# A change to a kernel

A Trainium2 kernel in raw Bass. Each change is traced through the code before it is run; then its result is given, and at the end why.

## The inputs

From the reference program:

~~~python
D_MODEL = 2048
BATCH = 1
SEQ = 256
DEPTH = 1
DEC_BATCH = 8
DEC_SEQ = 1
PAST_LEN = 2048
PAGE_SIZE = 128
HEAD_DIM = 128
N_HEADS = D_MODEL // HEAD_DIM
N_HEADS_SB = N_HEADS // 4
N_HEADS_MEM = 4
N_HEADS_DIL = N_HEADS - N_HEADS_SB - N_HEADS_MEM
W_DIL = N_HEADS_DIL * HEAD_DIM
W_SB = N_HEADS_SB * HEAD_DIM
W_MEM = N_HEADS_MEM * HEAD_DIM
PROJ_W = 3 * W_DIL + 3 * W_SB + W_MEM
DIL_PATTERNS = ((128, 1), (512, 4), (2048, 16))
WIN_MAX = max(w for w, _ in DIL_PATTERNS)
N_MEM = 256
D_FF = ((8 * D_MODEL // 3 + 255) // 256) * 256
ROPE_THETA = 10000.0
RMS_EPS = 1e-6
HALF_STEP = 0.5
Q_BLOCK = 128
ATTN_SCALE = HEAD_DIM ** -0.5
SB_BIAS_INIT = -6.0
POOL_NUM, POOL_DEN = 5, 4
kernel_name = 'hymba_dilated_stickbreak_memory_decoder_step'
~~~

The reference program's inputs, by name, type and shape:

~~~text
x_prompt: float32 [1, 256, 2048]
x_sample: float32 [8, 1, 2048]
mem_prompt: float32 [1, 256, 2048]
cache_win_k: float32 [1, 8, 2048, 8, 128]
cache_win_v: float32 [1, 8, 2048, 8, 128]
cache_sb_k: float32 [1, 160, 128, 4, 128]
cache_sb_v: float32 [1, 160, 128, 4, 128]
cache_mem_k: float32 [1, 8, 256, 4, 128]
cache_mem_v: float32 [1, 8, 256, 4, 128]
page_table: int32 [8, 16]
g_ffn1_pre: float32 [1, 2048]
w_ffn1_gu: float32 [1, 2048, 11264]
w_ffn1_down: float32 [1, 5632, 2048]
g_ffn1_post: float32 [1, 2048]
g_mix_pre: float32 [1, 2048]
w_in: float32 [1, 2048, 5120]
sb_bias: float32 [1, 4]
g_mem: float32 [1, 2048]
w_mem_kv: float32 [1, 2048, 1024]
g_out_a: float32 [1, 1024]
g_out_b: float32 [1, 512]
g_out_m: float32 [1, 512]
w_out: float32 [1, 2048, 2048]
g_mix_post: float32 [1, 2048]
g_ffn2_pre: float32 [1, 2048]
w_ffn2_gu: float32 [1, 2048, 11264]
w_ffn2_down: float32 [1, 5632, 2048]
g_ffn2_post: float32 [1, 2048]
~~~

## The kernel

This version passes the check below. Parts that the changes do not touch are left out, as marked.

~~~python
from contextlib import ExitStack
import numpy as np
import concourse.bass as bass
from concourse import mybir
F32 = mybir.dt.float32
F32R = mybir.dt.float32r
I32 = mybir.dt.int32
ACT = mybir.ActivationFunctionType
ALU = mybir.AluOpType
AX = mybir.AxisListType
P = 128
D_MODEL = 2048
SEQ = 256
DEC = 8
TOK = SEQ + DEC
KT = D_MODEL // P
D_FF = 5632
FF_STEPS = D_FF // 512
PAST = 2048
PAGE = 128
PAGES = PAST // PAGE
HD = 128
H_WIN, H_SB, H_MEM = 8, 4, 4
HEADS = H_WIN + H_SB + H_MEM
W_WIN, W_SB, W_MEM = H_WIN * HD, H_SB * HD, H_MEM * HD
N_MEM = 256
SCALE = HD ** -0.5
EPS = 1e-6
FAR = -1e30
RAW_SLOTS = 4
UNIT_SLOTS = 4
AHEAD = 3
CH_FFN1 = 0
CH_MEM = CH_FFN1 + 12 * FF_STEPS
CH_IN = CH_MEM + 8
CH_OUT = CH_IN + 40
CH_FFN2 = CH_OUT + 16
CH_END = CH_FFN2 + 12 * FF_STEPS
G_MEM, G_PRE1, G_POST1, G_PREM, G_OUT, G_POSTM, G_PRE2, G_POST2 = range(0, 128, 16)
IN_GROUPS = [6, 7, 0, 1, 9, 2, 3, 4, 5, 8]
Q_GROUPS = {0: H_WIN, 2: 0, 3: 4, 4: H_WIN + H_SB}
KV_GROUPS = {1: 8, 5: 0, 6: 4, 7: 12, 8: 16, 9: 20}
KB, VA = 8, 12
TURNED_GROUPS = (2, 3, 5, 6)
ADD_AT = (11, 13, 19, 21, 35, 37, 43, 45)
WIN_PARTS = [(1920, 1, 128), (0, 16, 96), (1536, 4, 96)]
TILES_B = PAGES // 2 + 3 + 1
SB_TILES = DEC * PAGES // 2
MEM_TILE = TILES_B - 1
K_SLOTS = 6
V_SLOTS = 10
TILES = DEC * TILES_B
def key_tile(t):
    if t < SB_TILES:
        return divmod(t, PAGES // 2)
    t -= SB_TILES
    return (t, MEM_TILE) if t < DEC else ((t - DEC) // 3, PAGES // 2 + (t - DEC) % 3)
def value_tile(t):
    if t < PAGES // 2:
        return 0, t
    b, r = divmod(t - PAGES // 2, 12)
    if b == DEC - 1:
        return b, PAGES // 2 + r
    return (b + 1, r // 3 * 2 + r % 3) if r % 3 < 2 else (b, PAGES // 2 + r // 3)
def tile_rows(k):
    return WIN_PARTS[k - PAGES // 2][2] if PAGES // 2 <= k < MEM_TILE else P
SUM_ORDER = [(0, 0)] + [(kind, b + 1 - kind) for b in range(DEC - 1) for kind in range(2)] + [(1, DEC - 1)]
def sum_of(t):
    b, k = value_tile(t)
    return SUM_ORDER.index((int(k >= PAGES // 2), b))
def sums_ended(t):
    return [sum_of(t)] if t >= 0 and value_tile(t)[1] in (PAGES // 2 - 1, MEM_TILE) else []
REST = range(TILES * HEADS // (HEADS + 2), TILES)
PICK_AT, ROOTS_AT = TILES - 3, REST[4]
def share(i, part):
    first, last = TILES * i // (HEADS + 2), TILES * (i + 1) // (HEADS + 2)
    at = (first, first + 2, first + 4, last)
    return range(at[part], at[part + 1])
def decoder_step(nc, x_prompt, x_sample, mem_prompt, win_k, win_v, sb_k, sb_v, mem_k, mem_v, page_table,
                 gains, w_gu, w_down, w_in, sb_bias, w_mem_kv, w_out, consts, outs):
    (y_prompt, y_sample, nwk_p, nwv_p, nsk_p, nsv_p, nmk_p, nmv_p, nwk_s, nwv_s, nsk_s, nsv_s) = outs
    with ExitStack() as ctx:
        def sb(name, shape, dt=F32, where=ctx):
            return where.enter_context(nc.sbuf_tensor(name, shape, dt))
        def sem(name):
            return ctx.enter_context(nc.semaphore(name))
# ... lines 87 to 97 left out
        G = sb("G", [P, P])
        ident = sb("ident", [P, P])
        ones = sb("ones", [P, P])
        tri = sb("tri", [P, P])
        cosT = sb("cosT", [P, TOK])
        sinT = sb("sinT", [P, TOK])
        win_count = sb("win_count", [P, 2, SEQ])
        sb_mask = sb("sb_mask", [P, 2, SEQ])
        part_count = sb("part_count", [P, 3])
# ... lines 107 to 180 left out
        ps = [ctx.enter_context(nc.psum_tensor(f"ps{i}", [P, 512], F32)) for i in range(8)]
        x_park = nc.dram_tensor("x_park", (P, KT * TOK), F32, kind="Internal").ap()
# ... lines 183 to 188 left out
        NORMS = ["ffn1", "post1", "mix", "out_a", "out_b", "out_m", "postm", "ffn2", "post2"]
        PREPS = ["mem", "ffn1", "mix", "out", "ffn2"]
# ... lines 191 to 215 left out
        UPDATES = ["mix", "ffn2", "end"]
# ... lines 217 to 219 left out
        k_used = sem("k_used")
        v_weighed, sum_taken, sum_picked = sem("v_weighed"), sem("sum_taken"), sem("sum_picked")
        new_prod, new_score = sem("new_prod"), sem("new_score")
        top_part, top_all, p_arg, p_exp, p_ready, den_done = (
# ... lines 224 to 237 left out
        def nth(name):
            return NORMS.index(name) + 1
        def unit_of(chunk):
            return 2 * chunk
        def raw_unit(c):
            chunk, n = divmod(c, 2)
            beside = CH_IN <= chunk < CH_IN + 8 or CH_OUT <= chunk < CH_OUT + 8
            return raw[:, chunk % RAW_SLOTS, n:4:2] if beside else raw[:, chunk % RAW_SLOTS, 2 * n:2 * n + 2]
        def key_slot(t):
            s = t % K_SLOTS
            return head_space[:, 1024 * s:1024 * s + 1024] if s < 2 else k_cache[:, s - 2]
        def value_slot(t):
            s = t % V_SLOTS
            return v_cache[:, s] if s < V_SLOTS - 3 else late_values[:, s - V_SLOTS + 3]
        def row_slot(n):
            return rows[:, n] if n < 2 else late_rows[:, n - 2]
        def block_bank(g, j):
            return 4 * g + j if g < 2 else (4 * (g - 2) + j) % 6
        def is_sb(h):
            return H_WIN <= h < H_WIN + H_SB
        def per_head(ap, n):
            return ap.rearrange("p (b h) -> p b h", h=n)
        def halves(ap):
            return ap.rearrange("p (b a h) -> p a b h", a=2, h=4)
        def heads_first(ap):
            return ap.rearrange("p h b -> p b h")
        PIECES = [(t, q) for t in range(2) for q in range(4)]
        def row_piece(t, q):
            return out_rows[:, t, 512 * q:512 * q + 512]
        block = ctx.enter_context(nc.Block())
        @block.sync
        def _(sp):
            def load_const(tile, src):
                sp.dma_start(tile, src).then_inc(const_loaded, 16)
            def load_chunk(n, slot, src, first=False):
                if not first:
                    sp.wait_ge(lo_made, 2 * n - 6)
                sp.dma_start(raw[:, slot], src).then_inc(w_loaded[slot], 16)
            def load_pair(n, c, weights, cols, first=False):
                if not first:
                    sp.wait_ge(lo_made, 2 * n - 6)
                src = weights.rearrange("(k p) (g n) -> p g k n", p=P, n=512)[:, cols, 2 * c:2 * c + 2]
                sp.dma_start(raw[:, n % RAW_SLOTS].rearrange("p (g k) n -> p g k n", g=2), src
                             ).then_inc(w_loaded[n % RAW_SLOTS], 16)
            def load_neighbours(n, c, weights, col):
                sp.wait_ge(lo_made, 2 * n - 6)
                src = weights.rearrange("(k p) n -> p k n", p=P)[:, 2 * c:2 * c + 2, 512 * col:512 * col + 1024]
                sp.dma_start(raw[:, n % RAW_SLOTS].rearrange("p (k g) n -> p k (g n)", g=2), src
                             ).then_inc(w_loaded[n % RAW_SLOTS], 16)
            for tile, src in ((gain_rows, gains), (ident, consts["ident"]), (ones, consts["ones"])):
                sp.dma_start(tile[:], src).then_inc(first_loaded, 16)
            sp.dma_start(xs_rows[:], x_sample[:, 0].rearrange("b (k p) -> (b k) p", p=P)).then_inc(rows_loaded, 16)
# ... lines 290 to 292 left out
            for n in range(RAW_SLOTS):
                load_pair(n, n, w_gu[0][0], gate_and_up, first=True)
            for t in range(2):
                sp.dma_start(mem_space[:].rearrange("p k (t n) -> p k t n", t=2)[:, :, t],
# ... lines 297 to 300 left out
            load_const(sinT[:], consts["sin"])
            load_const(win_count[:], consts["win_count"])
            load_const(sb_mask[:], consts["sb_mask"])
            load_const(part_count[:], consts["part_count"])
# ... lines 305 to 308 left out
            def ffn(l, base):
                wgu = w_gu[l][0].rearrange("(k p) n -> p k n", p=P)
                wdn = w_down[l][0].rearrange("(k p) n -> p k n", p=P)
                def gate_up(i, n):
                    for half in range(2):
                        for c in range(4):
                            load_chunk(n + 4 * half + c, c,
                                       wgu[:, 4 * c:4 * c + 4, bass.ds(i * 512 + half * D_FF, 512)])
                def down(i, n):
                    for q in range(4):
                        load_chunk(n + q, q, wdn[:, bass.ds(i * 4, 4), 512 * q:512 * q + 512])
                for c in range(8):
                    if base + c >= RAW_SLOTS:
                        load_pair(base + c, c, w_gu[l][0], gate_and_up)
                for pair in range(0, (FF_STEPS - 1) // 2):
                    i = pair * 2 + 1
                    for a in range(2):
                        gate_up(i + a, i * 12 + (base - 4 + 12 * a))
                        down(i + (a - 1), i * 12 + (base + 4 + 12 * a))
                down(FF_STEPS - 1, base + 12 * FF_STEPS - 4)
# ... lines 329 to 360 left out
            def load_keys(t):
                b, k = key_tile(t)
                if t >= K_SLOTS:
                    sp.wait_ge(k_used, t - K_SLOTS + 1)
                load_tile(b, k, key_slot(t), k_loaded[t % K_SLOTS], sb_k, win_k, mem_k)
# ... lines 366 to 407 left out
        def _(pe):
            def unit(v, slot, rh, rl, k0, bank, width, first, last, done=None, guard=None):
                pe.wait_ge(lo_made, v + 1)
                for j in range(4):
                    if first and guard is not None:
                        guard(j)
                    out = ps[bank[j] if isinstance(bank, list) else bank + j][:, 0:width]
                    for kk in range(2):
                        w_hi = wh[:, slot, kk, P * j:P * j + P]
                        w_lo = wl[:, slot, kk, P * j:P * j + P]
                        pe.matmul(out, w_hi, rh(k0 + kk), start=first and kk == 0, stop=False)
                        pe.matmul(out, w_hi, rl(k0 + kk), start=False, stop=False)
                        mm = pe.matmul(out, w_lo, rh(k0 + kk), start=False, stop=last and kk == 1)
                    if last and j < 3:
                        mm.then_inc(done, 1)
                mm.then_inc(unit_used, 1)
            def group(v, width, bank, done, guard, between=None):
                for c in range(8):
                    if c == 5 and between is not None:
                        between()
                    unit(v + c, c % UNIT_SLOTS, lambda k: xh[:, k, 0:width], lambda k: xl[:, k, 0:width],
                         2 * c, bank, width, c == 0, c == 7, done, guard)
            def two_groups(v, width, banks, done, guard, ready, between, turn=None):
                for c in range(8):
                    pe.wait_ge(ready, 2 * c + 2)
                    for n in range(2):
                        if c == 0 and n == 1 and turn is not None:
                            turn()
                        if c == 7 and n == 1:
                            between()
                        unit(v + 2 * c + n, (2 * c + n) % UNIT_SLOTS, lambda k: xh[:, k, 0:width],
                             lambda k: xl[:, k, 0:width], 2 * c, banks[n], width, c == 0, c == 7, done[n], guard[n])
            def sum_beside(name):
                pe.wait_ge(squared[name], KT)
                pe.matmul(ps[0][:, TOK:512], ones[:], acc[:, 0, 0:512 - TOK], start=True, stop=True,
                          skip_group_check=True)
                pe.matmul(ps[1][:, TOK:2 * TOK + TOK - 512], ones[:], acc[:, 0, 512 - TOK:TOK], start=True, stop=True,
                          skip_group_check=True).then_inc(summed, 1)
            def sum_partitions(name, bank, a=0, width=TOK):
                pe.wait_ge(squared[name], {"out_a": H_WIN, "out_b": H_SB, "out_m": H_MEM}.get(name, KT))
                pe.matmul(ps[bank][:, 0:width], ones[:], acc[:, a, 0:width], start=True, stop=True
                          ).then_inc(summed, 1)
            pe.wait_ge(first_loaded, 16 * 3)
            pe.transpose(ps[7][:, 0:P], gain_rows[:], ident[:]).then_inc(gains_turned, 1)
            for _ in range(14):
                pe.matmul(ps[6][:, 0:P], ones[:], ident[:], start=True, stop=True)
            pe.wait_ge(gains_ready, 1)
            pe.wait_ge(rows_loaded, 48)
# ... lines 456 to 463 left out
            def turn_memory(part):
                pe.wait_ge(mem_scaled, 2)
                pe.wait_ge(g_read[0], 4 * (part + 2) + 4)
                for k in range(4 * part, 4 * part + 4):
                    for t in range(2):
                        mm = pe.transpose(ps[k % 4][:, P * t:P * t + P], mem_space[:, k, P * t:P * t + P], ident[:])
                    mm.then_inc(mem_turned, 1)
            def ffn(l, base, name, guard_g, guard_u, bank_free):
                u0 = unit_of(base)
                def gate_up(s, v):
                    def g_guard(j):
                        pe.wait_ge(g_read[l], (s - 1) * 4 + (j + 1))
                        pe.wait_ge(y_added[l], s * 16 + (j + 1 - 8))
                    def u_guard(j):
                        pe.wait_ge(u_read[l], (s - 1) * 4 + (j + 1))
                        pe.wait_ge(y_added[l], s * 16 + (j + 1 - 4))
                    memory = l == 0 and 2 <= s < 6
                    group(v, TOK, 0, g_done[l], g_guard)
                    group(v + 8, TOK, 4, u_done[l], u_guard, between=(lambda: turn_memory(s - 2)) if memory else None)
                    if memory:
                        pe.wait_ge(mem_turn_read, 4 * (s - 2) + 4)
                def down(i, par, v, end=False):
                    def guard(q, j):
                        if q >= 2:
                            pe.wait_ge(y_added[l], i * 16 + (16 + 4 * (q - 2) + j + 1))
                        elif end:
                            pe.wait_ge(y_added[l], i * 16 + (8 + 4 * q + j + 1))
                        else:
                            pe.wait_ge((g_read[l], u_read[l])[q], i * 4 + (4 + j + 1))
                    pe.wait_ge(hl_made[l], i * 4 + 4)
                    for q in range(4):
                        for c in range(2):
                            unit(v + (2 * q + c), (2 * q + c) % UNIT_SLOTS,
                                 lambda k: hh[:, par, k], lambda k: hl[:, par, k],
                                 2 * c, 4 * (q % 2), TOK, c == 0, c == 1, d_done[l], lambda j: guard(q, j))
                bank_free()
                two_groups(u0, TOK, (0, 4), (g_done[l], u_done[l]), (guard_g, guard_u), xl_ready[name],
                           lambda: sum_beside(name))
                for pair in range(0, (FF_STEPS - 1) // 2):
                    i = pair * 2 + 1
                    for a in range(2):
                        v = i * 24 + (u0 - 8 + 24 * a)
                        gate_up(i + a, v)
                        down(i + (a - 1), a % 2, v + 16)
                down(FF_STEPS - 1, (FF_STEPS - 1) % 2, u0 - 8 + 24 * FF_STEPS, end=True)
            def wait_one(j, s, n):
                if j == 0:
                    pe.wait_ge(s, n)
            ffn(0, CH_FFN1, "ffn1", lambda j: None, lambda j: None, lambda: pe.wait_ge(turn_read, KT + 1))
            u_mem = unit_of(CH_MEM)
            def value_unit(c):
                v, slot = u_mem + 2 * c + 1, (2 * c + 1) % UNIT_SLOTS
                pe.wait_ge(lo_made, v + 1)
                for t in range(2):
# ... lines 518 to 520 left out
                    for kk in range(2):
                        x_hi = xh[:, 2 * c + kk, P * t:P * t + P]
                        x_lo = xl[:, 2 * c + kk, P * t:P * t + P]
                        pe.matmul(out, x_hi, wh[:, slot, kk], start=c == 0 and kk == 0, stop=False)
                        pe.matmul(out, x_hi, wl[:, slot, kk], start=False, stop=False)
                        mm = pe.matmul(out, x_lo, wh[:, slot, kk], start=False, stop=c == 7 and kk == 1)
                    if c == 7 and t == 0:
                        mm.then_inc(memv_done, 1)
                mm.then_inc(unit_used, 1)
# ... lines 530 to 537 left out
            def turn_memory_keys():
                pe.wait_ge(rooted, nth("post1"))
                pe.wait_ge(memk_read, 4)
                for t in range(2):
                    for h in range(H_MEM):
                        mm = pe.transpose(ps[6 + t][:, P * h:P * h + P], memkT[:, h, P * t:P * t + P], ident[:])
                    mm.then_inc(memk_turned, 1)
            u_in = unit_of(CH_IN)
            def in_group(g):
                def free(j):
                    pe.wait_ge(in_read, max(8, 4 * g + j - 5))
                group(g * 8 + u_in, TOK, [block_bank(g, j) for j in range(4)], in_done, free)
            def spread(f):
# ... lines 551 to 563 left out
                for h in range(4):
                    q = qT[:, head + h, SEQ + b:SEQ + b + 1]
                    mm = pe.matmul(ps[bank][:, HD * h:HD * h + HD], q.to_broadcast([P, P]), ident[:], start=True,
                                   stop=True)
                mm.then_inc(q_spread, 1)
            def values_read(j):
                if j < 2:
                    pe.wait_ge(memv_read, j + 1)
                else:
                    pe.wait_ge(mem_rows_made, j - 1)
# ... lines 574 to 582 left out
            for f in range(10, 32):
# ... lines 584 to 596 left out
                if f == 27:
                    pe.wait_ge(new_prod, 2)
                    pe.matmul(ps[4][:, 0:64], ones[:], small[:, 0, 0:64], start=True, stop=True).then_inc(new_score, 1)
                    pe.wait_ge(s_spent, 1)
                    pe.matmul(ps[5][:], tri[:], spent[:], start=True, stop=False, skip_group_check=True)
                    pe.wait_ge(pages_summed, 5)
                    page = DEC * H_SB
                    pe.matmul(ps[5][:, 0:512 - page], ones[:], soft[:, page:512], start=False, stop=True,
                              skip_group_check=True).then_inc(s_rem, 1)
            def add_weights():
                pe.wait_ge(p_ready, 3)
                for c in range(3):
                    pe.matmul(ps[4][:, 64:128], ones[:], zw[:, 2 * c:2 * c + 2].rearrange("p a b h -> p b a h"), start=c == 0, stop=c == 2)
                for c in range(2):
                    mm = pe.matmul(ps[4][:, 128:160], ones[:], zm[:, c], start=c == 0, stop=c == 1)
                mm.then_inc(den_done, 1)
            def score(i):
# ... lines 614 to 616 left out
                if H_WIN <= h < H_WIN + H_SB:
                    for t in range(2):
                        mm = pe.matmul(ps[bank][:, SEQ * t:SEQ * t + SEQ],
                                       kv[:, KB + h - H_WIN, P * t:P * t + P], qT[:, h, 0:SEQ],
                                       start=True, stop=True)
                else:
                    keys = kv[:, h, 0:SEQ] if h < H_WIN else memkT[:, h - H_WIN - H_SB]
                    for t in range(2):
                        mm = pe.matmul(ps[bank][:, SEQ * t:SEQ * t + SEQ], qT[:, h, P * t:P * t + P], keys,
                                       start=True, stop=True)
                mm.then_inc(scored, 1)
            def turn(i):
# ... lines 629 to 632 left out
                if H_WIN <= h < H_WIN + H_SB:
                    out = ps[bank]
                    pe.matmul(out[:, 0:SEQ], tri[:], spent[:, 0:SEQ], start=True, stop=False)
                    pe.matmul(out[:, 0:SEQ], ones[:], spent[:, SEQ:512], start=False, stop=True)
                    mm = pe.matmul(out[:, SEQ:512], tri[:], spent[:, SEQ:512], start=True, stop=True)
                else:
                    for kt in range(2):
                        for qt in range(2):
                            mm = pe.transpose(ps[bank][:, SEQ * kt + P * qt:SEQ * kt + P * qt + P],
                                              sm[:, i % 2, qt, P * kt:P * kt + P], ident[:])
                mm.then_inc(c_made, 1)
            def weigh(i):
                h = i
                if i >= 1:
                    pe.wait_ge(o_read, i)
                pe.wait_ge(pt_made, i + 1)
                for kt in range(2):
                    if h < H_WIN + H_SB:
                        val = v_rows[:, kt, HD * h:HD * h + HD]
                    else:
                        at = HD * (h - H_WIN - H_SB)
                        val = memv[:, kt, at:at + HD]
                    mm = pe.matmul(ps[4][:, 0:SEQ], val, pT[:, i % 2, kt], start=kt == 0, stop=kt == 1)
                mm.then_inc(o_done, 1)
            pe.wait_ge(kv_rows_made, 18)
            score(0)
            score(1)
            def weigh_values(t):
                b, k = value_tile(t)
                n, number = tile_rows(k), sum_of(t)
                pe.wait_ge(v_loaded[t % V_SLOTS], 32 * (t // V_SLOTS + 1))
                if k in (0, PAGES // 2) and number >= 3:
                    pe.wait_ge(sum_taken, number - 2)
                for j in range(2):
                    values = value_slot(t)[0:n, 512 * j:512 * j + 512]
                    if k < PAGES // 2:
                        q, first, last = (2 * k + j) % 4, k < 2, k >= PAGES // 2 - 2
                        by = zsb[:, 2 * k + j].rearrange("p b h -> p (b h)")
                    elif k < MEM_TILE:
                        pe.wait_ge(p_ready, 3)
                        c = k - PAGES // 2
                        q, first, last = j, c == 0, c == 2
                        by = zw[0:n, 2 * c + j].rearrange("p b h -> p (b h)")
                    else:
                        q, first, last = 2 + j, True, True
                        by = zm[:, j].rearrange("p b h -> p (b h)")
                    mm = pe.matmul(ps[5 + number % 3][32 * q:32 * q + 32, :], by, values, start=first, stop=last)
                mm.then_inc(v_weighed, 1)
            def pick_sums(paged):
                pe.wait_ge(sum_taken, 2 * DEC - 2 if paged else 2 * DEC)
                for h in range(HEADS):
                    if is_sb(h) != paged:
                        continue
                    kind = 0 if is_sb(h) else 1 + h // 4 if h < H_WIN else 3
                    at = HD * (h % 4)
                    mm = pe.matmul(ps[6][:, DEC * h:DEC * h + DEC], sums[:, 0 if is_sb(h) else 1, at:at + HD],
                                   pick[:, kind, h % 4:4 * DEC:4], start=True, stop=True)
                mm.then_inc(sum_picked, 1)
            pe.wait_ge(s_weight, 1)
            for i in range(HEADS):
                for part in range(2):
                    for t in share(i, part):
                        weigh_values(t)
                if i == 0:
                    add_weights()
                    pe.wait_ge(banks_open, 1)
                if i >= 1:
                    weigh(i - 1)
                if i + 2 < HEADS:
                    score(i + 2)
                for t in share(i, 2):
                    weigh_values(t)
                turn(i)
            for t in REST:
                weigh_values(t)
                if t == REST[1]:
                    weigh(HEADS - 1)
                if t == ROOTS_AT:
                    for i, name in enumerate(("out_a", "out_b", "out_m")):
                        sum_partitions(name, i, a=i, width=SEQ)
                if t == PICK_AT:
                    pick_sums(True)
            pick_sums(False)
            pe.wait_ge(sample_sq, 3)
            pe.matmul(ps[3][:, 0:3 * DEC], ones[:], acc[:, :, SEQ:TOK], start=True, stop=True).then_inc(sample_summed, 1)
            u_out = unit_of(CH_OUT)
            two_groups(u_out, TOK, (4, 0), (out_done, out_done),
                       (lambda j: wait_one(j, o_read, HEADS), lambda j: wait_one(j, sample_rooted, 3)),
                       xl_ready["out"], lambda: None)
            for g in range(2, 4):
                group(u_out + 8 * g, TOK, 4 * ((g + 1) % 2), out_done,
                      lambda j: pe.wait_ge(out_read, 4 * (g - 2) + j + 1))
            pe.wait_ge(out_read, 12)
            pe.wait_ge(squared["postm"], KT - 4)
            pe.matmul(ps[4][:, 0:TOK], ones[:], acc[:, 0], start=True, stop=False)
            for n in range(4):
                pe.wait_ge(sq_made["postm"], KT - 4 + n + 1)
                mm = pe.matmul(ps[4][:, 0:TOK], ones[:], out_sq[:, n], start=False, stop=n == 3)
            mm.then_inc(summed, 1)
            ffn(1, CH_FFN2, "ffn2", lambda j: wait_one(j, rooted, nth("postm")), lambda j: None, lambda: None)
            def turn_rows(i):
                t, q = PIECES[i % 8]
                source = xT if i < 8 else y
                if i >= 8:
                    pe.wait_ge(y_scaled["end"], 4 * q + 4)
                if 7 <= i < 11 or i >= 15:
                    pe.wait_ge(rows_taken_dve, i - 6 if i < 11 else i - 10)
                elif i >= 11:
                    pe.wait_ge(rows_taken_act, i - 10)
                for k in range(4 * q, 4 * q + 4):
                    mm = pe.transpose(ps[i % 7][:, P * (k % 4):P * (k % 4) + P], source[:, k, P * t:P * t + P], ident[:])
                mm.then_inc(rows_turned, 1)
            def sum_tokens(square, first, last):
                for n, tokens in enumerate((square[:, 0:P], square[:, P:SEQ])):
                    pe.matmul(ps[7][:, n:n + 1], tokens, ones[:, 0:1], start=first and n == 0, stop=last,
                              skip_group_check=True)
                return pe.matmul(ps[7][:, 2:2 + DEC], ones[:], square[:, SEQ:TOK], start=False, stop=last,
                                 skip_group_check=True)
            pe.wait_ge(y_added[1], 16 * FF_STEPS + 12)
            for i in range(4):
                turn_rows(i)
            pe.wait_ge(y_added[1], 16 + 16 * FF_STEPS)
            pe.wait_ge(squared["post2"], KT - 4)
            sum_tokens(acc[:, 0], True, False)
            for n in range(4):
                pe.wait_ge(sq_made["post2"], KT - 4 + n + 1)
                mm = sum_tokens(last_sq[:, n], False, n == 3)
                if n < 3:
                    turn_rows(4 + n)
            mm.then_inc(summed, 1)
            for i in range(7, 16):
                turn_rows(i)
            pe.wait_ge(rows_taken_dve, 6)
            pe.wait_ge(sample_gathered, 1)
            pe.transpose(ps[2][:, 0:P], old_sample[:], ident[:]).then_inc(rows_turned, 1)
            pe.wait_ge(sample_gathered, 2)
            pe.wait_ge(rows_taken_dve, 7)
            pe.transpose(ps[3][:, 0:P], new_sample[:], ident[:]).then_inc(rows_turned, 1)
        @block.scalar
        def _(act):
            def split(c, i=0, per=24):
                if isinstance(i, int):
                    c, i = i * per + c, 0
                    if c >= unit_of(CH_END):
                        return
                raw_slot = (c // 2) % RAW_SLOTS
                if c % 2 == 0:
                    act.wait_ge(w_loaded[raw_slot], i * (per // 8 * 16) + 16 * (c // 8 + 1))
                if c >= UNIT_SLOTS or not isinstance(i, int):
                    act.wait_ge(unit_used, i * per + (c - UNIT_SLOTS + 1))
                act.activation(wh[:, c % UNIT_SLOTS], raw_unit(c), ACT.Copy
                               ).then_inc(hi_made, 1)
            def upper(name, k, ready, n, gain):
                act.wait_ge(ready, n)
                src = qT if name == "out" else mem_space if name == "mem" else xT
                width = N_MEM if name == "mem" else TOK
                scale = 1.0 if gain is None else G[:, gain + k:gain + k + 1]
                act.activation(xh[:, k, 0:width], src[:, k, 0:width], ACT.Copy, scale=scale
                               ).then_inc(xh_ready[name], 1)
            def take_root(name, bank, size, before, half=False, width=TOK):
                act.wait_ge(summed, nth(name))
                if before is not None:
                    act.wait_ge(r_ready, nth(before))
                f = 4.0 if half else 1.0
                act.activation(root[:, 0:width], ps[bank][:, 0:width], ACT.Sqrt, scale=f / size,
                               bias=eps[:, 1:2] if half else eps[:, 0:1]).then_inc(rooted, 1)
            def root_beside(name, before):
                act.wait_ge(summed, nth(name))
                if before is not None:
                    act.wait_ge(r_ready, nth(before))
                act.activation(root[:, 0:512 - TOK], ps[0][:, TOK:512], ACT.Sqrt, scale=1.0 / D_MODEL, bias=eps[:, 0:1])
                act.activation(root[:, 512 - TOK:TOK], ps[1][:, TOK:2 * TOK + TOK - 512], ACT.Sqrt,
                               scale=1.0 / D_MODEL, bias=eps[:, 0:1]).then_inc(rooted, 1)
            def square(name, k, src, ready=None, n=0):
                if ready is not None:
                    act.wait_ge(ready, n)
                last = name in ("post2", "postm") and k >= KT - 4
                if k >= 2 and not last:
                    act.wait_ge(squared[name], k - 1)
                kept = out_sq if name == "postm" else last_sq
# ... lines 813 to 818 left out
            def squares_behind(name, c):
                if c >= 1:
                    for k in (2 * c - 2, 2 * c - 1):
                        square(name, k, xT)
# ... lines 823 to 825 left out
            def upper_pair(name, c, ready, n, gain):
                if c < 8:
                    for k in (2 * c, 2 * c + 1):
                        upper(name, k, ready, n + k + 1, gain)
            def square_memory(t):
                act.wait_ge(mem_loaded, 32)
                if t == 1:
                    act.wait_ge(mem_squared, 1)
                act.activation(mem_square[:], mem_space[:, :, P * t:P * t + P], ACT.Square,
                               accum_out=mem_sum[:, t:t + 1]).then_inc(mem_squared, 1)
            def root_memory():
                act.wait_ge(mem_squared, 2)
                act.activation(mem_r[:], mem_sum[:], ACT.Sqrt, scale=1.0 / D_MODEL, bias=eps[:, 0:1]
                               ).then_inc(mem_rooted, 1)
            def scale_memory():
                act.wait_ge(mem_inverted, 1)
                for t in range(2):
                    rows_of = mem_space[:, :, P * t:P * t + P]
                    act.activation(rows_of, rows_of, ACT.Copy, scale=mem_r[:, t:t + 1]).then_inc(mem_scaled, 1)
            def take_memory(part):
                for k in range(4 * part, 4 * part + 4):
                    act.wait_ge(mem_turned, k + 1)
                    act.activation(mem_space[:, k], ps[k % 4][:, 0:N_MEM], ACT.Copy).then_inc(mem_turn_read, 1)
            def memory_upper(c):
                if c == 0:
                    act.wait_ge(unit_used, unit_of(CH_MEM) - 16)
                    act.wait_ge(mem_turn_read, KT)
                upper_pair("mem", c, mem_turn_read, 0, G_MEM)
            def ffn(l, base, name, ready, ready_n, gain, before):
                u0 = unit_of(base)
                def silu(s):
                    for j in range(4):
                        act.wait_ge(g_read[l], s * 4 + (j + 1))
                        act.activation(gate[:, j], gate[:, j], ACT.Silu).then_inc(silu_done[l], 1)
                def upper_h(s, par):
                    for j in range(4):
                        act.wait_ge(u_read[l], s * 4 + (j + 1))
                        act.activation(hh[:, par, j], hidden[:, j], ACT.Copy).then_inc(hh_made[l], 1)
# ... lines 864 to 883 left out
                for pair in range(0, (FF_STEPS - 1) // 2):
                    i = pair * 2 + 1
                    for a in range(2):
# ... lines 887 to 890 left out
                        for c in range(8, 16):
                            split(at + c, i)
                            if c == 13 and l == 0 and 2 <= i + a < 6:
                                take_memory(i + a - 2)
                        upper_h(i + a, (1 + a) % 2)
                        if l == 0 and i + a == 1:
                            scale_memory()
                        for c in range(16, 24):
                            split(at + c, i)
                            if l == 0 and i + a == FF_STEPS - 1 and c % 2 == 1:
                                memory_upper((c - 16) // 2)
                post = ("post1", "post2")[l]
# ... lines 903 to 914 left out
            def end_rows():
                act.wait_ge(summed, nth("post2"))
                act.activation(end_root[:], ps[7][:, 0:2 + DEC], ACT.Sqrt, scale=4.0 / D_MODEL, bias=eps[:, 1:2]
                               ).then_inc(rooted, 1)
                for i in range(4, 8):
                    act.wait_ge(rows_turned, i + 1)
                    act.activation(row_piece(*PIECES[i]), ps[i % 7][:], ACT.Copy).then_inc(rows_taken_act, 1)
                act.wait_ge(rows_turned, 17)
                act.activation(sample_rows[:], ps[2][:, 0:P], ACT.Copy).then_inc(rows_taken_act, 1)
            ffn(0, CH_FFN1, "ffn1", turn_read, 1, G_PRE1, None)
            u_mem, u_in = unit_of(CH_MEM), unit_of(CH_IN)
            def mix_upper(c):
                if c < 8:
                    act.wait_ge(unit_used, u_mem + 2 * c + 2)
                    upper_pair("mix", c, x_ready["mix"], 0, G_PREM)
            for c in range(8):
                split(u_mem + 2 * c + AHEAD)
                if c == 2:
                    take_root("post1", 6, D_MODEL, "ffn1", half=True)
                if c >= 4:
                    mix_upper(c - 4)
# ... lines 936 to 948 left out
            def swap_halves(n):
                act.wait_ge(in_read, 4 * TURNED_GROUPS[n] + 4)
                if n >= 1:
                    act.wait_ge(roped, 2 * n)
                act.activation(swap[0:64], by_sin[64:128], ACT.Copy).then_inc(swapped, 1)
                act.activation(swap[64:128], by_sin[0:64], ACT.Copy).then_inc(swapped, 1)
# ... lines 955 to 975 left out
            def softplus_neg(first):
                act.wait_ge(act_step, first)
                act.activation(soft[:], zt[:], ACT.Abs).then_inc(act_step, 1)
                act.wait_ge(act_step, first + 1)
                act.activation(soft[:], soft[:], ACT.Exp, scale=-1.0).then_inc(act_step, 1)
                act.wait_ge(act_step, first + 2)
                act.activation(soft[:], soft[:], ACT.Ln, bias=1.0).then_inc(s_soft, 1)
# ... lines 983 to 1040 left out
            def take_output(i):
                act.wait_ge(o_done, i + 1)
                act.activation(qT[:, i, 0:SEQ], ps[4][:, 0:SEQ], ACT.Copy
                               ).then_inc(o_read, 1)
# ... lines 1045 to 1084 left out
        def _(dve):
            steps = 0
            def step(ins):
                nonlocal steps
                ins.then_inc(dve_step, 1)
                steps += 1
            def settle():
                dve.wait_ge(dve_step, steps)
            def split(c, i=0, per=24):
                if isinstance(i, int):
                    c, i = i * per + c, 0
                    if c >= unit_of(CH_END):
                        return
                dve.wait_ge(hi_made, i * per + (c + 1))
                dve.tensor_tensor(wl[:, c % UNIT_SLOTS], raw_unit(c),
                                  wh[:, c % UNIT_SLOTS].bitcast(F32), ALU.subtract).then_inc(lo_made, 1)
            def lower(name, k, gain):
                dve.wait_ge(xh_ready[name], k + 1)
                src = qT if name == "out" else mem_space if name == "mem" else xT
                width = N_MEM if name == "mem" else TOK
                up = xh[:, k, 0:width].bitcast(F32)
                if gain is None:
                    dve.tensor_tensor(xl[:, k, 0:width], src[:, k, 0:width], up, ALU.subtract
                                      ).then_inc(xl_ready[name], 1)
                else:
                    dve.scalar_tensor_tensor(out=xl[:, k, 0:width], in0=src[:, k, 0:width],
                                             scalar=G[:, gain + k:gain + k + 1], in1=up,
                                             op0=ALU.mult, op1=ALU.subtract).then_inc(xl_ready[name], 1)
            def invert(name, dst, width=TOK):
                dve.wait_ge(rooted, nth(name))
                dve.reciprocal(dst[:, 0:width], root[:, 0:width]).then_inc(r_ready, 1)
            def block_ready(j, done, group, last_unit):
                if j < 3:
                    dve.wait_ge(done, group * 3 + (j + 1))
                else:
                    dve.wait_ge(unit_used, last_unit + 1)
# ... lines 1121 to 1131 left out
            def lower_pair(name, c, gain):
                if c < 8:
                    for k in (2 * c, 2 * c + 1):
                        lower(name, k, gain)
            def update_pair(name, c, gain):
                if c < 8:
                    for k in (2 * c, 2 * c + 1):
                        dve.scalar_tensor_tensor(out=y[:, k], in0=y[:, k], scalar=G[:, gain + k:gain + k + 1],
                                                 in1=r_post[:], op0=ALU.mult, op1=ALU.mult
                                                 ).then_inc(y_scaled[name], 1)
            def ffn(l, base, name, gain, post_gain, then, bring_in=None):
                u0 = unit_of(base)
                def take_gate(s, v):
                    for j in range(4):
                        block_ready(j, g_done[l], s, v + (14 if s == 0 else 7))
                        dve.tensor_tensor(gate[:, j], ps[j][:, 0:TOK], r_pre[:], ALU.mult).then_inc(g_read[l], 1)
                def take_up(s, v, par):
                    def rest(j):
                        dve.wait_ge(hh_made[l], s * 4 + (j + 1))
                        dve.tensor_tensor(hl[:, par, j], hidden[:, j], hh[:, par, j].bitcast(F32), ALU.subtract
                                          ).then_inc(hl_made[l], 1)
# ... lines 1153 to 1160 left out
                def take_down(i, q, v):
                    for j in range(4):
                        b = 4 * q + j
                        block_ready(j, d_done[l], i * 4 + q, v + 2 * q + 1)
                        dve.wait_ge(y_added[l], i * 16 + (b + 1))
                        dve.tensor_tensor(y[:, b], y[:, b], ps[4 * (q % 2) + j][:, 0:TOK], ALU.add
                                          ).then_inc(y_added[l], 1)
                if bring_in is not None:
                    bring_in(0)
                    bring_in(1)
                else:
                    split(0)
                lower_pair(name, 0, gain)
                if bring_in is not None:
                    bring_in(2)
                else:
# ... lines 1177 to 1179 left out
                for c in range(8):
                    split(u0 + 2 * c + AHEAD)
                    if bring_in is not None:
                        bring_in(c + 3)
                    lower_pair(name, c + 2, gain)
# ... lines 1185 to 1192 left out
                for pair in range(0, (FF_STEPS - 1) // 2):
                    i = pair * 2 + 1
                    for a in range(2):
# ... lines 1196 to 1203 left out
                        for q in range(4):
                            split(at + 16 + 2 * q + AHEAD, i)
                            split(at + 17 + 2 * q + AHEAD, i)
                            take_down(i + (a - 1), q, v + 16)
                            if l == 0 and i + a == FF_STEPS - 1:
                                lower_pair("mem", q, G_MEM)
                v = u0 - 8 + 24 * FF_STEPS
# ... lines 1211 to 1250 left out
            def take_projection(g):
# ... lines 1252 to 1254 left out
                turned = g in TURNED_GROUPS
                if turned and g > TURNED_GROUPS[0]:
                    dve.wait_ge(swapped, 2 * TURNED_GROUPS.index(g))
                for j in range(4):
# ... lines 1259 to 1265 left out
            def add_turned(n, half):
                dve.wait_ge(swapped, 2 * n + 2)
                g = TURNED_GROUPS[n]
                x, at = (qT, Q_GROUPS[g]) if g in Q_GROUPS else (kv, KV_GROUPS[g])
                part = x[:, at + 2 * half:at + 2 * half + 2]
                dve.wait_ge(in_read, 4 * g + 4)
                dve.tensor_tensor(part, part, swap[:, 2 * half:2 * half + 2], ALU.add).then_inc(roped, 1)
# ... lines 1273 to 1365 left out
            step(dve.tensor_scalar(mask_far[:].rearrange("p t s -> p (t s)"),
                                   win_count[:].rearrange("p t s -> p (t s)"), 0.5, FAR, ALU.is_lt, ALU.mult))
            settle()
            dve.memset(mx[:], 0.0).then_inc(banks_open, 1)
# ... lines 1370 to 1400 left out
            def second_pass(i):
                par = i % 2
                dve.wait_ge(e_made, i + 1)
                if i < H_WIN:
                    for t in range(2):
                        step(dve.tensor_tensor_reduce(sm[:, par, t], sm[:, par, t], win_count[:, t], 1.0, 0.0,
                                                      ALU.mult, ALU.add, mx[:, par, 4 + t:5 + t]))
                    settle()
# ... lines 1409 to 1413 left out
            def remaining(i):
                dve.wait_ge(c_made, i + 1)
                dve.tensor_tensor(low[:], low[:], ps[2 + i % 2][:], ALU.subtract).then_inc(s_arg, 1)
            def mask_weights(i):
                dve.wait_ge(s_weight, 2 + i - H_WIN)
                out = pT[:, i % 2].rearrange("p t q -> p (t q)")
                dve.tensor_tensor(out, out, sb_mask[:].rearrange("p t s -> p (t s)"), ALU.mult
                                  ).then_inc(pt_made, 1)
            def take_sums(t):
                for number in sums_ended(t):
                    dve.wait_ge(v_weighed, t + 1)
                    dve.wait_ge(sum_taken, number)
                    kind, b = SUM_ORDER[number]
                    total, part = sums[:, kind], ps[5 + number % 3][:]
                    if b == 0:
                        dve.tensor_scalar(total, part, chosen[:, b:b + 1], None, ALU.mult).then_inc(sum_taken, 1)
                    else:
                        dve.scalar_tensor_tensor(out=total, in0=part, scalar=chosen[:, b:b + 1], in1=total,
                                                 op0=ALU.mult, op1=ALU.add).then_inc(sum_taken, 1)
            step(dve.tensor_reduce(chosen[:], pick[:, 0].rearrange("p (b h) -> p b h", h=4), AX.X, ALU.add))
            settle()
            first_pass(0)
            for i in range(HEADS):
                if i >= 1:
                    for t in share(i - 1, 2):
                        take_sums(t)
                if i >= 1 and is_sb(i - 1):
                    remaining(i - 1)
                if i + 1 < HEADS and not is_sb(i + 1):
                    first_pass(i + 1)
                if i >= 1 and is_sb(i - 1):
                    mask_weights(i - 1)
                if is_sb(i):
# ... lines 1447 to 1451 left out
            for t in [*share(HEADS - 1, 2), *REST]:
                take_sums(t)
                if t >= ROOTS_AT + 1 and t < ROOTS_AT + 4:
                    a = t - ROOTS_AT - 1
                    dve.wait_ge(rooted, nth("out_a") + a)
# ... lines 1457 to 1513 left out
            def gather_sample(dst, source):
                dve.tensor_copy(dst[:].rearrange("p (b k) -> p k b", b=DEC), source[:, :, SEQ:TOK]
                                ).then_inc(sample_gathered, 1)
# ... lines 1517 to 1542 left out
        def _(pool):
            steps = 0
            def settled(ins):
                nonlocal steps
                ins.then_inc(pool_step, 1)
                steps += 1
                pool.wait_ge(pool_step, steps)
            def squares(name, src, tiles, ready, a=0, width=TOK, before=None):
                if before is not None:
                    pool.wait_ge(summed, nth(before))
                for n, k in enumerate(tiles):
                    ready(k)
                    x = src[:, k, 0:width]
                    if n == 0:
                        pool.tensor_tensor(acc[:, a, 0:width], x, x, ALU.mult).then_inc(squared[name], 1)
                        continue
                    settled(pool.tensor_tensor(sq[:, k % 2, 0:width], x, x, ALU.mult))
                    pool.wait_ge(squared[name], n)
                    pool.tensor_tensor(acc[:, a, 0:width], acc[:, a, 0:width], sq[:, k % 2, 0:width], ALU.add
                                       ).then_inc(squared[name], 1)
                pool.wait_ge(squared[name], len(tiles))
            def add_square(name, k, before):
                if k == 0:
                    pool.wait_ge(summed, nth(before))
                pool.wait_ge(sq_made[name], k + 1)
                if k == 0:
                    pool.tensor_copy(acc[:, 0], sq[:, 0]).then_inc(squared[name], 1)
                else:
                    pool.wait_ge(squared[name], k)
                    pool.tensor_tensor(acc[:, 0], acc[:, 0], sq[:, k % 2], ALU.add).then_inc(squared[name], 1)
            def update(name, before=None):
                for k in range(KT + 4):
                    if k < KT:
                        pool.wait_ge(y_scaled[name], k + 1)
                        pool.tensor_tensor(xT[:, k], xT[:, k], y[:, k], ALU.add).then_inc(x_ready[name], 1)
                    if before is not None and k % 2 == 1 and k >= 5:
                        add_square(name, k - 5, before)
                        add_square(name, k - 4, before)
            def store(dst, src, s=stored):
                pool.dma_start(dst, src).then_inc(s, 16)
# ... lines 1583 to 1602 left out
            def ffn(l):
                for s in range(0, FF_STEPS):
                    for j in range(4):
                        pool.wait_ge(silu_done[l], s * 4 + (j + 1))
                        pool.tensor_tensor(gate[:, j], gate[:, j], r_pre[:], ALU.mult).then_inc(gate_ready[l], 1)
# ... lines 1608 to 1619 left out
            def split(c):
                pool.wait_ge(hi_made, c + 1)
                pool.tensor_tensor(wl[:, c % UNIT_SLOTS], raw_unit(c), wh[:, c % UNIT_SLOTS].bitcast(F32),
                                   ALU.subtract).then_inc(lo_made, 1)
# ... lines 1624 to 1669 left out
    before = (s.T < q.T).astype(f)
# ... lines 1671 to 1690 left out
def kernel(x_prompt, x_sample, mem_prompt, cache_win_k, cache_win_v, cache_sb_k, cache_sb_v,
# ... lines 1692 to 1700 left out
    def given(name, a):
        a = _np.ascontiguousarray(a)
        arrays[name] = a
        return nc.dram_tensor(name, a.shape, _mybir.dt.from_np(a.dtype), kind="ExternalInput").ap()
# ... lines 1705 to 1719 left out
    outs = [nc.dram_tensor(f"out_{i}", s, _mybir.dt.float32, kind="ExternalOutput").ap()
# ... lines 1721 to 1725 left out
~~~

## The check

Each version is built for the chip and then run in the instruction-level simulator with its race detector on. The run must end, and the outputs must be finite and agree with the reference within bounds. A version can fail by a data race, a semaphore race, a deadlock, NaN or inf, wrong values, a read of memory that it has not written, or a refusal by the build. The simulator fills memory that was never written with NaN and refuses most reads of bytes that still belong to an earlier tile.

## Change 1, to the kernel above

~~~diff
--- before.py
+++ after.py
@@ -678,9 +678,18 @@
                         by = zm[:, j].rearrange("p b h -> p (b h)")
                     mm = pe.matmul(ps[5 + number % 3][32 * q:32 * q + 32, :], by, values, start=first, stop=last)
                 mm.then_inc(v_weighed, 1)
+            def keep_busy(n, width):
+                for _ in range(n):
+                    pe.matmul(ps[7][:, 0:width], ones[:], win_count[:].rearrange("p t s -> p (t s)")[:, 0:width],
+                              start=True, stop=True)
             def pick_sums(paged):
+                if not paged:
+                    pe.wait_ge(sum_taken, 2 * DEC - 1)
+                    keep_busy(2, P)
                 pe.wait_ge(sum_taken, 2 * DEC - 2 if paged else 2 * DEC)
                 for h in range(HEADS):
+                    if not paged and h % 4 == 3:
+                        keep_busy(1, P)
                     if is_sb(h) != paged:
                         continue
                     kind = 0 if is_sb(h) else 1 + h // 4 if h < H_WIN else 3
@@ -713,8 +722,10 @@
                 if t == PICK_AT:
                     pick_sums(True)
             pick_sums(False)
+            keep_busy(5, P)
             pe.wait_ge(sample_sq, 3)
             pe.matmul(ps[3][:, 0:3 * DEC], ones[:], acc[:, :, SEQ:TOK], start=True, stop=True).then_inc(sample_summed, 1)
+            keep_busy(10, P)
             u_out = unit_of(CH_OUT)
             two_groups(u_out, TOK, (4, 0), (out_done, out_done),
                        (lambda j: wait_one(j, o_read, HEADS), lambda j: wait_one(j, sample_rooted, 3)),
@@ -729,6 +740,7 @@
                 pe.wait_ge(sq_made["postm"], KT - 4 + n + 1)
                 mm = pe.matmul(ps[4][:, 0:TOK], ones[:], out_sq[:, n], start=False, stop=n == 3)
             mm.then_inc(summed, 1)
+            keep_busy(6, 512)
             ffn(1, CH_FFN2, "ffn2", lambda j: wait_one(j, rooted, nth("postm")), lambda j: None, lambda: None)
             def turn_rows(i):
                 t, q = PIECES[i % 8]
~~~

### Trace

1. Hunks in order.
   - Hunk 1 adds `keep_busy(n, width)`: PE matmuls into `ps[7][:, 0:width]`, stationary `ones`, moving `win_count`, with `start=True, stop=True` and no increment. In `pick_sums(False)` it adds a wait `sum_taken >= 15`, two such matmuls, and one more at h = 3, 7, 11, 15.
   - Hunk 2 adds five (width 128) before the `sample_sq` wait, and ten after the `ps[3]` matmul.
   - Hunk 3 adds six of width 512 after the postm sum, before `ffn(1, ...)`.

2. Operand legality. `win_count` is `[P, 2, SEQ]` F32; its flattened view is `[128, 512]`, and slices 0:128 and 0:512 fit. `ones` is `[128, 128]` F32. The output is 128 x 512 fp32, 2048 bytes, exactly one bank. `ps[5][:]` from `tri` and `spent` already has that size. SBUF inputs and a PSUM output are legal for TensorE.

3. Who else holds `ps[7]` in hunk 1? Value sums use `ps[5 + number % 3]`. `SUM_ORDER` has 1 + 14 + 1 = 16 entries: 0 is (0,0), 1 is (0,1), 2 is (1,0), and the tail is 13 = (0,7), 14 = (1,6), 15 = (1,7). Banks: 13 in `ps[6]`, 14 in `ps[7]`, 15 in `ps[5]`.
   Tile check: TILES = 8 * 12 = 96. t = 91 gives b = 6, r = 11, so (6, 11), the memory tile, which ends sum 14. t = 92..95 give b = 7, k = 8..11, which is sum 15.

4. Does the wait for 15 cover the read of sum 14? `take_sums` waits `v_weighed >= t + 1` and `sum_taken >= number`, reads `ps[7]`, and increments on that reading instruction. For number 14 that makes the count 15. The chain admits one increment at a time, so 15 can only mean sums 0..14 were read. `ps[7]` has no DVE reader left, and DVE's pending read of sum 15 is in `ps[5]`, another bank. No collision.

5. Can the new wait stall? Sum 14 needs `v_weighed >= 92`; PE has issued t = 91 and all of REST, up to 95, before `pick_sums(False)`. The following wait for 16 is stricter, so 15 adds no dependency. For `pick_sums(True)` at PICK_AT = 93, both new branches are guarded by `not paged`, so nothing changes at 14.

6. Do the fillers at h = 3, 7, 11, 15 disturb the picks or the signal? Picks write `ps[6]`; a start flag clears bits only in its own bank, as the Trainium skill's PSUM page states. Every pick is its own start/stop matmul. For `mm.then_inc(sum_picked, 1)`, `mm` is the local of `pick_sums`; `keep_busy` assigns none. The last unpaged h is 15: its filler comes first, then its pick, which stays `mm`. The increment remains on the right matmul.

7. Hunk 2: are other readers of `ps[7]` live? Roots of out_a, out_b, out_m use banks 0, 1, 2; samples use `ps[3]`; picks `ps[6]`; `take_output` reads `ps[4]`. None is bank 7. Next, `two_groups` starts at bank 4, so j = 3 writes `ps[7]` with `start=True`. Matmuls complete in program order by the TensorE page, so the filler is overwritten and leaves no residue.

8. Hunk 3. Output groups use bases 4, 0, then g = 2: 4 * (3 % 2) = 4, and g = 3: 4 * (4 % 2) = 0. Guards wait `out_read` 1..4 for g = 2 and 5..8 for g = 3, pairing increments with blocks. `pe.wait_ge(out_read, 12)` precedes the postm sum, so group 2's `ps[7]` block is read. Group 3 is in banks 0..3 and the postm sum in `ps[4]`. The final accumulation in `ps[4]` is closed, and `mm.then_inc(summed, 1)` is before the fillers. `ffn` later opens its up group at bank 4 with start flags, overwriting `ps[7]`.

9. Who fills `win_count` before PE reads it, since PE names no `const_loaded` wait? SP loads it. DVE reads it for `mask_far`, runs `settle()`, then the memset increments `banks_open`; PE waits `banks_open >= 1` in iteration i = 0. DVE's own load wait is in a left-out line, but its printed read precedes the release. PE is thus ordered behind the load through DVE.

10. Is `win_count` rewritten later? It is a separate tensor held in the outer `ctx`; printed uses are reads in `mask_far` and `second_pass`. Reads together with PE do not conflict. No printed line writes it after the load; the left-out alias lines are not guessed at.

11. Weighing. No fault emerges. The riskiest access is the first filler into `ps[7]` against DVE's read of sum 14, closed by `pe.wait_ge(sum_taken, 2 * DEC - 1)`. The next is hunk 3's, closed by `pe.wait_ge(out_read, 12)`. Filler results are never consumed, so values should be unchanged. The forecast is a pass.

Verdict before the run: it passes the check (chance of passing: 92 in 100).

### Result

The version passed the check. It also gave the right result on a Trainium2 chip.

## Why change 1 passed

A near version failed with a data race:

~~~text
PsumBankConflict: PSUM bank conflict (core 0): PE WRITE(ps7) and the earlier DVE READ(ps7) both use PSUM bank 7, partitions 0-31, and nothing orders them: the earlier instruction is DVE instruction #2494 and engine PE is only synchronized with DVE instructions through #2492.
[cut]
~~~

From that version to this one:

~~~diff
--- before.py
+++ after.py
@@ -685,4 +685,5 @@
             def pick_sums(paged):
                 if not paged:
+                    pe.wait_ge(sum_taken, 2 * DEC - 1)
                     keep_busy(2, P)
                 pe.wait_ge(sum_taken, 2 * DEC - 2 if paged else 2 * DEC)
~~~

The weakest place is the first `keep_busy(2, P)` in `pick_sums(False)`. It makes PE write `ps[7]` while DVE may still read that bank in `take_sums`. `SUM_ORDER` puts sum 14 at (1, 6), and 14 % 3 = 2 selects `ps[7]`. Sum 15 uses `ps[5]`.

`pe.wait_ge(sum_taken, 2 * DEC - 1)` demands 15. Each reading instruction adds one, and `dve.wait_ge(sum_taken, number)` chains them, so 15 means that sums 0 to 14 have been read.

Without that line, PE's strongest earlier wait on this semaphore is 14, from `pick_sums(True)`, which covers only sums 0 to 13. The near version lacked exactly this wait, and the checker reported a PE write to `ps7` against an earlier DVE read of `ps7`: DVE #2494, with PE synchronized only through #2492. The message does not name the sum; #2494 is likely the read of sum 14 and #2492 that of sum 13.

The deciding rule is in the Trainium skill's PSUM page: two engines must not access one bank and quadrant at once. The message enforces it as a bank conflict when nothing orders the pair. The full version also gave the right result on the chip; the near version on a chip is not run.

The trace in hindsight. Steps 3 and 4 decided it: bank 7 holds sum 14, and a count of 15 proves it was read. The recount agrees: t = 91 gives tile (6, 11), t = 92 to 95 belong to sum 15, and the `out_read` guards run 1 to 4 and 5 to 8, then 12. Step 5's no-stall argument also holds.

Step 9's "PE names no `const_loaded` wait" is not established, because PE lines are left out; its order through `banks_open` stands on printed lines, except for DVE's own load wait. Steps 7 and 10 also lean partly on left-out lines for other bank 7 readers and for aliasing of `win_count`. The clean simulator run settles these doubts for the checker.

To carry over. When filler matmuls are added into a PSUM bank that rotating partial sums also use, work out which sum last occupied that bank and check that PE waits for the count incremented by its reader before the first filler.
